# A change to a kernel

A Trainium2 kernel in Tile. Each change is traced through the code before it is run; then its result is given, and at the end why.

## The inputs

From the reference program:

~~~python
D_MODEL = 1024
BATCH = 1
SEQ = 2048
DEPTH = 1
DEC_BATCH = 1
DEC_SEQ = 32
PAST_LEN = 2048
CHUNK = 64
PAST_CHUNKS = 8
BAND = PAST_CHUNKS * CHUNK
W_LRU = D_MODEL // 2
LRU_BLOCKS = 8
LRU_BLOCK = W_LRU // LRU_BLOCKS
CONV_W = 4
RG_C = 8.0
HEAD_DIM = 64
W_ATT = D_MODEL // 2
N_HEADS = W_ATT // HEAD_DIM
MAX_REL = 256
PLE_DIM = 256
EPS = 1e-6
NEG = -1e30
IN_WIDTH = 2 * W_LRU + 4 * W_ATT
SPLITS = [W_LRU, 2 * W_LRU, 2 * W_LRU + W_ATT, 2 * W_LRU + 2 * W_ATT, 2 * W_LRU + 3 * W_ATT]
kernel_name = 'hybrid_rglru_chunkband_stream_step'
_drawn_inputs = setup_inputs
def setup_inputs(seed: int = 0) -> dict:
    key = jax.random.key(seed)
    ks = jax.random.split(key, 32)
    nrm = lambda k, s, sc: jax.random.normal(k, s, jnp.float32) * sc
    keep_s = min(BAND, PAST_LEN)
    u = jax.random.uniform(ks[20], (DEPTH, W_LRU), jnp.float32, 0.9, 0.999) ** (1.0 / RG_C)
    return {
        'x_prompt': nrm(ks[0], (BATCH, SEQ, D_MODEL), 1.0),
        'x_sample': nrm(ks[1], (DEC_BATCH, DEC_SEQ, D_MODEL), 1.0),
        'p_prompt': nrm(ks[2], (DEPTH, BATCH, SEQ, PLE_DIM), 1.0),
        'p_sample': nrm(ks[3], (DEPTH, DEC_BATCH, DEC_SEQ, PLE_DIM), 1.0),
        'cache_k': nrm(ks[4], (DEPTH, DEC_BATCH, keep_s, N_HEADS, HEAD_DIM), 1.0),
        'cache_v': nrm(ks[5], (DEPTH, DEC_BATCH, keep_s, N_HEADS, HEAD_DIM), 1.0),
        'state_conv': nrm(ks[6], (DEPTH, DEC_BATCH, CONV_W - 1, W_LRU), 1.0),
        'state_lru': nrm(ks[7], (DEPTH, DEC_BATCH, W_LRU), 0.5),
        'norm_g': 1.0 + nrm(ks[8], (DEPTH, D_MODEL), 0.01),
        'w_in': nrm(ks[9], (DEPTH, D_MODEL, IN_WIDTH), D_MODEL ** -0.5),
        'conv_w': nrm(ks[10], (DEPTH, CONV_W, W_LRU), CONV_W ** -0.5),
        'conv_b': nrm(ks[11], (DEPTH, W_LRU), 0.01),
        'gate_a_w': nrm(ks[12], (DEPTH, LRU_BLOCKS, LRU_BLOCK, LRU_BLOCK), LRU_BLOCK ** -0.5),
        'gate_a_b': nrm(ks[13], (DEPTH, W_LRU), 0.01),
        'gate_x_w': nrm(ks[14], (DEPTH, LRU_BLOCKS, LRU_BLOCK, LRU_BLOCK), LRU_BLOCK ** -0.5),
        'gate_x_b': nrm(ks[15], (DEPTH, W_LRU), 0.01),
        'lru_lambda': jnp.log(u / (1.0 - u)),
        'q_norm_g': 1.0 + nrm(ks[16], (DEPTH, HEAD_DIM), 0.01),
        'k_norm_g': 1.0 + nrm(ks[17], (DEPTH, HEAD_DIM), 0.01),
        'rel_bias': nrm(ks[18], (DEPTH, 2 * MAX_REL + 1, N_HEADS), 0.1),
        'w_out': nrm(ks[19], (DEPTH, W_LRU + W_ATT, D_MODEL), (W_LRU + W_ATT) ** -0.5),
        'ple_norm_g': 1.0 + nrm(ks[21], (DEPTH, D_MODEL), 0.01),
        'w_ple_gate': nrm(ks[22], (DEPTH, D_MODEL, D_MODEL), D_MODEL ** -0.5),
        'w_ple_proj': nrm(ks[23], (DEPTH, PLE_DIM, D_MODEL), PLE_DIM ** -0.5),
    }
def setup_inputs(seed=0):
    import zlib
    import numpy as np
    out = dict(_drawn_inputs(seed))
    spreads = {}
    factors = {'cache_k': 2.861,
     'norm_g': 5.959,
     'gate_a_b': 53.511,
     'gate_x_b': 34.258,
     'q_norm_g': 8.0,
     'k_norm_g': 5.711,
     'rel_bias': 8.0,
     'ple_norm_g': 64.0,
     'conv_b': 6.633}
    for name, (base, spread) in spreads.items():
        noise = np.random.default_rng([zlib.crc32(name.encode()), seed]).standard_normal(out[name].shape)
        drawn = base * np.exp(spread * noise) if base else spread * noise
        out[name] = __import__('jax').numpy.asarray(drawn.astype(out[name].dtype))
    for name, factor in factors.items():
        out[name] = (out[name] * factor).astype(out[name].dtype)
    return out
~~~

## The kernel

This version passes the check below. Parts that the changes do not touch are left out, as marked.

~~~python
import math
from contextlib import ExitStack, nullcontext
import concourse.bass as bass
import concourse.tile as tile
from concourse import mybir
from concourse._compat import with_exitstack
F32 = mybir.dt.float32
F16 = mybir.dt.float16
BF16 = mybir.dt.bfloat16
U32 = mybir.dt.uint32
AF = mybir.ActivationFunctionType
OP = mybir.AluOpType
AX = mybir.AxisListType
PSUM = bass.MemoryType.PSUM
DRAM = bass.MemoryType.DRAM
D = 1024
SEQ = 2048
NS = 32
NT = SEQ // 128
CW = 256
NCH = SEQ // CW
H = 8
HD = 64
EPS = 1e-6
EXPMASK = 0x7F800000
LN1024 = 10.0 * math.log(2.0)
SAMPLE = -1
LAG, SP = 5, 3
@with_exitstack
def hybrid_layer(
# ... lines 31 to 33 left out
    w_in, gate_a_w, gate_x_w, w_out, w_ple_gate, w_ple_proj,
    cols, gains, rel_bias,
    y_prompt, y_sample, out_pk, out_pv, out_sk, out_sv, out_small,
):
    nc = tc.nc
    def pool(name, bufs=1, space=None, stack=ctx, side="left"):
        kw = dict(name=name, bufs=bufs)
        if space is not DRAM:
            kw["side"] = side
        if space is not None:
            kw["space"] = space
        if space is not DRAM:
            kw["reuse_waits"] = "tile"
        return stack.enter_context(tc.tile_pool(**kw))
    cp = pool("const")
    dp = pool("dram", space=DRAM)
    sm = pool("small", bufs=2)
    col = cp.tile([128, 64], F32, name="col")
    nc.sync.dma_start(col, cols)
    gq_b = cp.tile([128, HD], F32, name="gq_b")
    gk_b = cp.tile([128, HD], F32, name="gk_b")
    G, PG, CWT, CB, BA, BX, LAM, SCV, SLR = 0, 8, 16, 32, 36, 40, 44, 48, 60
    def c1(name, n=1):
        return cp.tile([128, n], F32, name=name)
    pw = c1("pw", 8)
    nc.vector.memset(pw, -0.5)
    def floor2(dst, src):
        nc.vector.tensor_scalar(dst, src, 1e-30, None, op0=OP.max)
        nc.vector.tensor_scalar(dst.bitcast(U32), dst.bitcast(U32), EXPMASK, None, op0=OP.bitwise_and)
    ident, ones = cp.tile([128, 128], BF16, name="ident"), cp.tile([128, 128], BF16, name="ones")
    nc.vector.memset(ones, 1.0)
    nc.gpsimd.affine_select(out=ident, in_=ones, compare_op=OP.is_equal, fill=0.0, base=0, pattern=[[-1, 128]],
                            channel_multiplier=1)
    def all_max(dst, src, after=None):
        p2 = sm.tile([128, 1], F32, tag="p2", name="p2")
        floor2(p2, src)
        dg = sm.tile([128, 128], BF16, tag="dg", name="dg", bufs=1)
        nc.vector.tensor_scalar(dg, ident, p2, None, op0=OP.mult)
        ps = ps_m.tile([128, 128], F32, tag="m", name="psm")
        with tc.issue_after(after.ins) if after else nullcontext():
            nc.tensor.matmul(ps, lhsT=ones, rhs=dg, start=True, stop=True)
        nc.vector.tensor_reduce(dst, ps, axis=AX.X, op=OP.max)
    def rstd(dst, ssq, mul, add, n=1):
        R = dst.shape[0]
        nc.gpsimd.tensor_scalar(dst, ssq, mul, add, op0=OP.mult, op1=OP.add)
        nc.gpsimd.tensor_tensor(dst, dst, pw[:R, :n], op=OP.pow)
    def absmax(dst, src):
        nc.vector.tensor_reduce(dst, src, axis=AX.X if len(src.shape) == 2 else AX.XY, op=OP.max,
                                apply_absolute_value=True)
    cAf, cLf = c1("cAf", 2), c1("cLf", 2)
    gmax = c1("gmax", 2)
    gb = c1("gb", 2)
    mbL = c1("mbL", NCH + 1)
    u_q, u_k, u_v, u_g, u_pe, u_xl, u_gl = (c1(f"u{j}") for j in range(7))
    u_out, u_pg = ([c1(f"u{n}{j}") for j in range(2)] for n in ("o", "p"))
    e_q, e_k, ratC = (c1(f"e{j}") for j in range(3))
    scP, nscP, iscP, ratS, sS, mbS, mgq = (c1(f"s{j}") for j in range(7))
    gkq0, gkqP, gkS = (c1(f"gkq{j}", HD) for j in range(3))
    gqS = gkq0
    xT_s = cp.tile([128, 16, NS], F16, name="xT_s")
    hl_s = cp.tile([128, 2, 4, NS], F16, name="hl_s")
    def rows(i):
        return NS if i == SAMPLE else 128
    def spool(name, shape, dtype, sample):
        return [dp.tile(shape, dtype, name=f"{name}{t}") for t in range(NT)] + [dp.tile(sample, dtype, name=f"{name}s")]
# ... lines 99 to 101 left out
    hl_d = [dp.tile([128, 2, 4, 128], F16, name=f"hld{t}") for t in range(NT)]
    kc_d = [dp.tile([128, 2, 1024], F16, name=f"kcd{j}") for j in range(4)]
    bias_d = dp.tile([128, H, 640], F32, name="biasd")
    att_s = dp.tile([NS, 512], F32, name="attds")
    wo_d = [dp.tile([128, 8, 2, 512], F16, name=f"wod{j}") for j in range(2)]
    wg_d = [dp.tile([128, 8, 2, 512], F16, name=f"wgd{j}") for j in range(2)]
    we_d = dp.tile([128, 2, 2, 2, 512], F16, name="wed")
    def w_max(absums, after=None):
        m = sm.tile([128, 1], F32, tag="m", name="m")
        nc.vector.tensor_reduce(m, absums, axis=AX.X, op=OP.max)
        ma = sm.tile([128, 1], F32, tag="ma", name="ma")
        all_max(ma, m, after)
        return ma
    def w_factors(ma, gcol, gsrc, u, u_mul):
# ... lines 116 to 119 left out
        r = sm.tile([128, 1], F32, tag="r", name="r")
        nc.vector.reciprocal(r, ma)
        nc.vector.tensor_scalar(u, ma, u_mul / mul, None, op0=OP.mult)
        sg = sm.tile([128, 8], F32, tag="sg", name="sg")
# ... lines 124 to 128 left out
    def split(hi, lo, src, s, hi_eng="pool"):
        if hi_eng == "pool":
            nc.gpsimd.tensor_scalar(hi, src, s, 1.0, op0=OP.mult, op1=OP.mult)
        elif hi_eng == "act":
            nc.scalar.activation(hi, src, AF.Copy, scale=s)
        else:
            nc.vector.tensor_scalar(hi, src, s, None, op0=OP.mult)
        nc.vector.scalar_tensor_tensor(lo, src, s, hi, op0=OP.mult, op1=OP.subtract)
    def T(tag, shape, dtype, bufs, p):
        return p.tile(shape, dtype, tag=tag, name=tag, bufs=bufs)
    def bc(v, R, n=HD):
        return v.unsqueeze(2).to_broadcast([R, v.shape[-1], n])
    def heads(t, R):
        return t[:R].rearrange("p (h d) -> p h d", h=H)
    def gain(g, R):
        return g[:R].unsqueeze(1).to_broadcast([R, H, HD])
    def products(ps, R, l, r, first, last):
        for j, (a, e) in enumerate(((0, 0), (0, 1), (1, 0))):
            if R == NS:
                m = nc.tensor.matmul(ps[j * NS:(j + 1) * NS], lhsT=l(a), rhs=r(e), start=first, stop=last)
            else:
                m = nc.tensor.matmul(ps[:R], lhsT=l(a), rhs=r(e), start=first and j == 0, stop=last and j == 2)
        return m
    def sum3(z, ps):
        nc.scalar.activation(z[:NS], ps[:NS], AF.Copy)
        for j in range(1, 3):
            nc.vector.tensor_tensor(z[:NS], ps[j * NS:(j + 1) * NS], z[:NS], op=OP.add)
# ... lines 156 to 164 left out
    ps_x = pool("ps_x", bufs=3, space=PSUM, stack=esl)
# ... lines 166 to 171 left out
    def Tp(tag, shape, dtype=F32, bufs=1):
        return (pv if tag in ("t512", "vTo", "ga") else pr).tile(shape, dtype, tag=tag, name=tag, bufs=bufs)
    xraw, xTa, xT = {}, {}, {}
    def load_x(i):
        x = Tp("x", [128, D], F32, 1)
        nc.sync.dma_start(x[:rows(i)], x_sample[0] if i == SAMPLE else x_prompt[0, i * 128:(i + 1) * 128, :])
        xraw[i] = x
    def prep_x(i):
        R, x = rows(i), xraw.pop(i)
        xn = Tp("xn", [128, 2, D], F16)
        ssq = sm.tile([128, 1], F32, tag="ssq", name="ssq")
        nc.scalar.activation(xn[:R, 0], x[:R], AF.Square, scale=2.0 ** -8, accum_out=ssq[:R])
        rs = sm.tile([128, 1], F32, tag="rs", name="rs")
        rstd(rs[:R], ssq[:R], 2.0 ** -14, EPS * 2.0 ** -20)
        split(xn[:R, 0], xn[:R, 1], x[:R], rs[:R])
        if i == SAMPLE:
            t = xT_s
        else:
            if i % 2 == 0:
                xT[i // 2] = T("xT", [128, 2, 16, 128], F16, 2, xtp)
            t = xT[i // 2][:, i % 2]
        xTa[i] = t
        return nc.sync.dma_start_transpose(out=t, in_=xn[:R].rearrange("p a b -> p (a b)"))
    wA = {b: wp.tile([128, 8, 2, 512], F16, tag="w", name=f"wA{b}") for b in (1, 0, 2, 3)}
    wl = [wlp.tile([128, 8, 2, 512], F16, name=f"wl{j}") for j in range(2)]
    wA[4], wA[5] = wl
    uA = {0: u_q, 1: u_k, 2: u_v, 3: u_g, 4: u_xl, 5: u_gl}
    def load_w_in(b, sts):
        c0 = 1024 + b * 512 if b < 4 else (b - 4) * 512
        for j in range(4):
            d = nc.sync.dma_start(sts[j], w_in[0, j * 256:(j + 1) * 256, c0:c0 + 512].rearrange("(k p) n -> p k n", p=128))
        return d
    HACT = {1: (1, 3, 5, 7)}
    def prep_w_in(b, sts):
        a = sm.tile([128, 4], F32, tag="abs4", name="abs4")
        for j in range(4):
            junk = Tp("hlA", [128, D], BF16, 2)
            nc.scalar.activation(junk, sts[j].rearrange("p a b -> p (a b)"), AF.Abs, accum_out=a[:, j:j + 1])
        with tc.high_priority():
            ma = w_max(a)
            sg = w_factors(ma, 0, G, uA[b], 2.0 ** -10)
        w = wA[b]
        for k in range(8):
            split(w[:, k, 0], w[:, k, 1], sts[k // 2][:, k % 2], sg[:, k:k + 1],
                  "act" if k in HACT.get(b, (0, 4)) else "pool")
    pj, last_mm = {}, []
    def proj(i, b):
        R = rows(i)
        ps = ps_p.tile([128, 512], F32, tag="p", name="psp")
        for k in range(8):
            m = products(ps, R, lambda a: xTa[i][:, a * 8 + k, :R], lambda e: wA[b][:, k, e], k == 0, k == 7)
        last_mm[:] = [m]
        if i == SAMPLE:
            z = Tp("t512", [128, 512], F32, 2)
            sum3(z, ps)
            ps = z
        pj[i, b] = ps
        POST[b](i)
    def head_norm(ps, R, mul, add):
        sq = Tp("t512", [128, 512], F32, 2)
        nc.scalar.activation(sq[:R], ps[:R], AF.Square)
        ssq = sm.tile([128, H], F32, tag="ssqh", name="ssqh")
        nc.vector.tensor_reduce(ssq[:R], heads(sq, R), axis=AX.X, op=OP.add)
        f = sm.tile([128, H], F32, tag="fh", name="fh")
        rstd(f[:R], ssq[:R], mul, add[:R], H)
        return f
    def post_k(i):
# ... lines 239 to 242 left out
        if i == SAMPLE or i >= NT - 4:
            ko = Tp("t512", [128, 512], F32, 2)
            nc.gpsimd.tensor_tensor(heads(ko, R), heads(kf, R), gain(gk_b, R), op=OP.mult)
            nc.sync.dma_start(out_sk if i == SAMPLE else out_pk[(i - NT + 4) * 128:(i - NT + 5) * 128, :], ko[:R])
        nc.gpsimd.tensor_tensor(heads(kf, R), heads(kf, R), gain(gkS if i == SAMPLE else gkqP, R), op=OP.mult)
        kN = Tp("kN", [128, H, 2, HD], F16)
        nc.scalar.activation(kN[:R, :, 0], heads(kf, R), AF.Copy)
        nc.vector.tensor_tensor(kN[:R, :, 1], heads(kf, R), kN[:R, :, 0], op=OP.subtract)
        t = Tp("kTo", [128, H, 128], F16, 1)
        nc.sync.dma_start_transpose(out=t[:, :, :R], in_=kN[:R].rearrange("p a b d -> p (a b d)"))
        nc.sync.dma_start(kv_d[i][:, 0, :H * R].rearrange("p (h n) -> p h n", h=H), t[:, :, :R])
    def post_q(i):
# ... lines 255 to 258 left out
        if i == SAMPLE:
            nc.gpsimd.tensor_tensor(heads(qf, R), heads(qf, R), gain(gqS, R), op=OP.mult)
        qN = Tp("qN", [128, 2, 512], F16)
        nc.scalar.activation(qN[:R, 0], qf[:R], AF.Copy)
        nc.gpsimd.tensor_tensor(qN[:R, 1], qf[:R], qN[:R, 0], op=OP.subtract)
        t = Tp("qTo", [128, 8, 128], F16, 1)
        nc.sync.dma_start_transpose(out=t[:, :, :R], in_=qN[:R].rearrange("p a b -> p (a b)"))
        nc.sync.dma_start(q_d[i], t[:, :, :R])
    def post_v(i):
        R, ps = rows(i), pj.pop((i, 2))
        t = Tp("vTo", [128, 2, 512], F16, 2)
        nc.scalar.activation(t[:R, 0], ps[:R], AF.Copy, scale=2.0 ** -20)
        nc.vector.scalar_tensor_tensor(t[:R, 1], ps[:R], 2.0 ** -20, t[:R, 0], op0=OP.mult, op1=OP.subtract)
        if i == SAMPLE or i >= NT - 4:
            vo = Tp("t512", [128, 512], F32, 2)
            nc.scalar.activation(vo[:R], ps[:R], AF.Copy, scale=u_v[:R])
            nc.sync.dma_start(out_sv if i == SAMPLE else out_pv[(i - NT + 4) * 128:(i - NT + 5) * 128, :], vo[:R])
        nc.sync.dma_start(kv_d[i][:R, 1], t[:R].rearrange("p a b -> p (a b)"))
    def post_g(i):
        R, ps = rows(i), pj.pop((i, 3))
        sg = Tp("t512", [128, 512], F32, 2)
        nc.scalar.activation(sg[:R], ps[:R], AF.Sigmoid, scale=u_g[:R])
        t = Tp("ga", [128, 512], F32, 1)
        nc.vector.scalar_tensor_tensor(t[:R], ps[:R], u_g[:R], sg[:R], op0=OP.mult, op1=OP.mult)
        nc.sync.dma_start(ga_d[i], t[:R])
    POST = {0: post_q, 1: post_k, 2: post_v, 3: post_g}
    def stg_tile():
        return T("stg", [128, 2, 512], F32, 3, pr)
    def background():
        def load(src):
            st = stg_tile()
            nc.sync.dma_start(st, src)
            return st
        def cache(src, j):
            return src[0, 0, j * 256:(j + 1) * 256].rearrange("(t p) h d -> p t (h d)", p=128)
        def bound(src):
            m = sm.tile([128, 2], F32, tag="ckm", name="ckm")
            for j in range(2):
                st = load(cache(src, j))
                yield
                absmax(m[:, j:j + 1], st)
            nc.vector.tensor_tensor(m[:, 0:1], m[:, 0:1], m[:, 1:2], op=OP.max)
            a = sm.tile([128, 1], F32, tag="cka", name="cka")
            for _ in range(4):
                yield
            all_max(a, m[:, 0:1], last_mm[0])
            return a
        m = yield from bound(cache_k)
        absmax(mgq, gk_b)
        nc.vector.scalar_tensor_tensor(m, mgq, 8.0, m, op0=OP.mult, op1=OP.max)
        floor2(mbS, m)
        nc.vector.reciprocal(sS, mbS)
        nc.vector.tensor_scalar(sS, sS, 2.0 ** 14, None, op0=OP.mult)
        nc.vector.tensor_scalar(gkS, gk_b, sS, None, op0=OP.mult)
        absmax(mgq, gq_b)
        floor2(mgq, mgq)
        nc.vector.tensor_scalar(ratS, mbS, 2.0 ** -28, iscP, op0=OP.mult, op1=OP.mult)
        nc.vector.tensor_tensor(ratS, ratS, mgq, op=OP.mult)
        nc.vector.reciprocal(mgq, mgq)
        nc.vector.tensor_scalar(gqS, gq_b, mgq, 0.5, op0=OP.mult, op1=OP.mult)
        for j in range(2):
            st = load(cache(cache_k, j))
            yield
            for d in range(2):
                src = st[:, d].rearrange("p (h d) -> p h d", h=H)
                kN = Tp("kN", [128, H, 2, HD], F16)
                nc.scalar.activation(kN[:, :, 0], src, AF.Copy, scale=sS)
                nc.vector.scalar_tensor_tensor(kN[:, :, 1], src, sS, kN[:, :, 0], op0=OP.mult, op1=OP.subtract)
                t = Tp("kTo", [128, H, 128], F16, 1)
# ... lines 328 to 334 left out
        nc.vector.tensor_scalar(sV, sV, 2.0 ** 14, None, op0=OP.mult)
        nc.vector.reciprocal(ratC, u_v)
        nc.vector.tensor_scalar(ratC, ratC, mbV, 2.0 ** -34, op0=OP.mult, op1=OP.mult)
        for j in range(2):
            st = load(cache(cache_v, j))
            yield
            for d in range(2):
                t = Tp("vTo", [128, 2, 512], F16, 2)
                split(t[:, 0], t[:, 1], st[:, d], sV)
                nc.sync.dma_start(kc_d[2 * j + d][:, 1], t.rearrange("p a b -> p (a b)"))
                yield
        for h in range(H):
            bq = stg_tile().rearrange("p a b -> p (a b)")[:, :384]
            nc.sync.dma_start(bq, bass.AP(tensor=ext_d.tensor, offset=ext_d.offset + 511 * h, ap=[[1, 128], [1, 384]]))
            yield
            b = stg_tile().rearrange("p a b -> p (a b)")[:, :640]
            nc.gpsimd.tensor_scalar(b[:, 256:], bq[:, ::-1], iscP, 1.0, op0=OP.mult, op1=OP.mult)
            nc.scalar.activation(b[:, 0:256], b[:, 256:257].to_broadcast([128, 256]), AF.Copy)
            nc.gpsimd.memset(b[0:64, 576:640], -1e30)
            nc.gpsimd.memset(b[64:128, 0:64], -1e30)
            nc.sync.dma_start(bias_d[:, h], b)
        def block(src, dst, n):
            c = slice(n * 512, n * 512 + 512)
            return [(src[k * 256:(k + 1) * 256, c], dst[:, 2 * k:2 * k + 2], 2 * k) for k in range(4)]
        jobs = [(u_out[n], None, 0, 1.0, block(w_out[0], wo_d[n], n)) for n in range(2)]
        jobs += [(u_pg[n], 1, PG, 2.0 ** -11, block(w_ple_gate[0], wg_d[n], n)) for n in range(2)]
        jobs.append((u_pe, None, 0, 0.5, [(w_ple_proj[0, :, n * 512:(n + 1) * 512], we_d[:, n], 0) for n in range(2)]))
        for u, gcol, gsrc, um, parts in jobs:
            a = sm.tile([128, 4], F32, tag="absT", name="absT")
            def get(src):
                return load(src.rearrange("(k p) n -> p k n", p=128))
            nxt = get(parts[0][0])
            for j in range(len(parts)):
                st = nxt
                nxt = get(parts[(j + 1) % len(parts)][0])
                yield
                junk = Tp("hlA", [128, D], BF16, 2)
                nc.scalar.activation(junk, st.rearrange("p a b -> p (a b)"), AF.Abs, accum_out=a[:, j:j + 1])
            for _ in range(4):
                yield
# ... lines 375 to 377 left out
            for j, (_, dst, k0) in enumerate(parts):
                st = nxt
                if j + 1 < len(parts):
                    nxt = get(parts[j + 1][0])
                yield
                for k in range(2):
                    hl = Tp("hlA", [128, 2, 512], F16, 2)
                    s = sg[:, k0 + k:k0 + k + 1] if gcol is not None else sg[:, 0:1]
                    split(hl[:, 0], hl[:, 1], st[:, k], s)
                    nc.sync.dma_start(dst[:, k], hl)
    lt = []
    def TL(tag, shape, dtype=F32, bufs=1):
        return lt[0].tile(shape, dtype, tag=tag, name=tag, bufs=bufs)
    def TC(name, shape, dtype=F32):
        return lc.tile(shape, dtype, name=name)
    gw, gwl = (TC(n, [128, 2, 4, 128], F16) for n in ("gw", "gwl"))
    sx, bxs, cl, bnd, ug = TC("sx", [128, 4]), TC("bxs", [128, 4]), TC("cl", [128, 4]), TC("bnd", [128, 2, 4]), TC("ug", [128, 1])
    small = TC("small", [128, 32])
    def lru_factors():
        g4 = stg_tile()
        gf = g4.rearrange("p a (b c) -> p a b c", b=4)
        for o in range(2):
            for t, src in enumerate((gate_a_w, gate_x_w)):
                e = t if o == 0 else 1 - t
                for d in range(2):
                    nc.sync.dma_start(gf[d * 64:(d + 1) * 64, o, :, e * 64:(e + 1) * 64],
                                      bass.AP(tensor=src.tensor, offset=src.offset + o * 4096,
                                              ap=[[64, 64], [8192, 4], [1, 64]]))
        xb, bd, sp_q, sp_p = (TC(n, [128, 4]) for n in ("xb", "bd", "spq", "spp"))
        nc.vector.tensor_reduce(xb, col[:, SCV:SCV + 12].rearrange("p (g k) -> p g k", k=3), axis=AX.X, op=OP.max,
                                apply_absolute_value=True)
        nc.vector.tensor_scalar(bd, xb, 0.0, 2.0 ** 35, op0=OP.mult, op1=OP.add)
        nc.vector.tensor_scalar(bd, bd, u_xl, None, op0=OP.mult)
        nc.vector.tensor_tensor(xb, xb, bd, op=OP.max)
        nc.vector.tensor_reduce(bd, col[:, CWT:CWT + 16].rearrange("p (k g) -> p g k", k=4), axis=AX.X, op=OP.add,
                                apply_absolute_value=True)
        nc.vector.tensor_tensor(bd, bd, xb, op=OP.mult)
        nc.vector.scalar_tensor_tensor(xb, col[:, CB:CB + 4], -1.0, col[:, CB:CB + 4], op0=OP.mult, op1=OP.max)
        nc.vector.tensor_tensor(bd, bd, xb, op=OP.add)
        floor2(bd, bd)
        nc.vector.reciprocal(sx, bd)
        nc.vector.tensor_scalar(sx, sx, 2.0 ** 14, None, op0=OP.mult)
        for o in range(2):
            for d in range(2):
                nc.scalar.activation(bnd[d * 64:(d + 1) * 64, o], bd[o * 64:(o + 1) * 64], AF.Copy)
            nc.scalar.activation(bxs[o * 64:(o + 1) * 64], col[(1 - o) * 64:(2 - o) * 64, BX:BX + 4], AF.Copy)
            nc.vector.tensor_tensor(gf[:, o], gf[:, o], bnd[:, o].unsqueeze(2).to_broadcast([128, 4, 128]), op=OP.mult)
        gm = sm.tile([128, 1], F32, tag="mm", name="gm")
        absmax(gm, g4)
        ga_ = sm.tile([128, 1], F32, tag="mma", name="gma")
        all_max(ga_, gm, last_mm[0])
        nc.vector.tensor_scalar(ug, ga_, 2.0 ** -28, None, op0=OP.mult)
        gs = sm.tile([128, 1], F32, tag="ms", name="gs")
        nc.vector.reciprocal(gs, ga_)
        nc.vector.tensor_scalar(gs, gs, 2.0 ** 14, None, op0=OP.mult)
        split(gw, gwl, gf, gs)
        lam = col[:, LAM:LAM + 4]
        sp_y, sp_z = xb, bd
        nc.vector.scalar_tensor_tensor(sp_y, lam, -1.0, lam, op0=OP.mult, op1=OP.max)
        nc.scalar.activation(sp_y, sp_y, AF.Exp, scale=-1.0)
        nc.vector.tensor_scalar(sp_z, sp_y, 2.0, None, op0=OP.add)
        nc.vector.reciprocal(sp_z, sp_z)
        nc.vector.tensor_tensor(sp_z, sp_z, sp_y, op=OP.mult)
        nc.vector.tensor_tensor(sp_q, sp_z, sp_z, op=OP.mult)
        nc.vector.memset(sp_p, 1.0 / 19.0)
        for j in range(8, -1, -1):
            nc.vector.tensor_tensor(sp_p, sp_p, sp_q, op=OP.mult)
            nc.vector.tensor_scalar(sp_p, sp_p, 1.0 / (2 * j + 1), None, op0=OP.add)
        nc.vector.tensor_tensor(sp_p, sp_p, sp_z, op=OP.mult)
        nc.vector.tensor_scalar(sp_y, lam, -1.0, 0.0, op0=OP.mult, op1=OP.max)
        nc.vector.scalar_tensor_tensor(sp_p, sp_p, 2.0, sp_y, op0=OP.mult, op1=OP.add)
        nc.vector.tensor_scalar(cl, sp_p, -8.0, None, op0=OP.mult)
    C, hist, xs_l, hlast = {}, {}, {}, {}
    def bc4(a, n):
        return a.unsqueeze(2).to_broadcast([128, 4, n])
    def width(c):
        return NS if c == SAMPLE else CW
    def l_proj(c, g):
        n = width(c)
        pt = ps_x.tile([128, 2, CW], F32, tag="x", name="psx")
        for j in range(2):
            i = 0
            for k in range(8):
                for a, e in ((0, 0), (0, 1), (1, 0)):
                    if c == SAMPLE:
                        rhs, o = xT_s[:, e * 8 + k], pt[:, j, :n]
                    else:
                        rhs = xT[c][:, :, e * 8 + k, :]
                        o = pt[:, j].rearrange("p (a b) -> p a b", a=2)
                    m = nc.tensor.matmul(o, lhsT=wl[j][:, k, a, g * 128:(g + 1) * 128], rhs=rhs, start=i == 0, stop=i == 23)
                    i += 1
        last_mm[:] = [m]
        if g == 0:
            b = "s" if c == SAMPLE else ""
            C[c] = {k: TL(k + b, [128, 4, n if b else CW], F32, nb) for k, nb in (("i4", 1 if b else 2), ("sl4", 1 if b else 2))}
        xl = TL("xl", [128, CW + 3])
        if c == 0:
            nc.vector.memset(xl[:, 0:3], 0.0)
        elif c == SAMPLE:
            nc.vector.tensor_copy(xl[:, 0:3], col[:, SCV + 3 * g:SCV + 3 * g + 3])
        else:
            nc.vector.tensor_copy(xl[:, 0:3], hist[g])
        nc.scalar.activation(xl[:, 3:3 + n], pt[:, 0, :n], AF.Copy, scale=u_xl)
        z = C[c]["sl4"][:, g, :n]
        nc.vector.tensor_scalar(z, pt[:, 1, :n], u_gl, None, op0=OP.mult)
        hb = small[:, (16 if c == SAMPLE else 0) + 3 * g:][:, :3] if c in (SAMPLE, NCH - 1) else \
            sm.tile([128, 3], F32, tag=f"hist{g}", name=f"hist{g}")
        nc.vector.tensor_copy(hb, xl[:, n:n + 3])
        if c != SAMPLE:
            hist[g] = hb
        xc = C[c]["i4"][:, g, :n]
        nc.gpsimd.tensor_scalar(xc, xl[:, 0:n], col[:, CWT + g:CWT + g + 1], col[:, CB + g:CB + g + 1],
                                op0=OP.mult, op1=OP.add)
        for k in range(1, 4):
            nc.vector.scalar_tensor_tensor(xc, xl[:, k:k + n], col[:, CWT + 4 * k + g:CWT + 4 * k + g + 1],
                                           xc, op0=OP.mult, op1=OP.add)
    def l_split(c, g):
        n = width(c)
        xc = C[c]["i4"][:, g, :n]
        X = TL("X", [128, 2, CW], F16, 2)
        for o in range(2):
            q, w = slice(o * 64, o * 64 + 64), slice((1 - o) * 64, (2 - o) * 64)
            nc.scalar.activation(X[q, o, :n], xc[q], AF.Copy, scale=sx[q, g:g + 1])
            nc.vector.scalar_tensor_tensor(X[w, o, :n], xc[q], sx[q, g:g + 1], X[q, o, :n], op0=OP.mult,
                                           op1=OP.subtract)
        xs_l[c, g] = X
    def l_gates(c, g):
        n = width(c)
        if g == 0:
            b = "s" if c == SAMPLE else ""
            for k in ("r4", "th4", "sq4"):
                C[c][k] = TL(k + b, [128, 4, n if b else CW])
        r, xc, i = (C[c][k][:, g, :n] for k in ("r4", "i4", "th4"))
        l_split(c, g)
        X = xs_l.pop((c, g))
        pt = ps_g.tile([128, 2, CW], F32, tag="g", name="psg")
        with tc.issue_after(last_mm[0].ins):
            for o in range(2):
                for w in (gw, gwl):
                    nc.tensor.matmul(pt[:, o, :n], lhsT=w[:, o, g], rhs=X[:, o, :n], start=w is gw, stop=w is gwl)
        for o in range(2):
            q, w = slice(o * 64, o * 64 + 64), slice((1 - o) * 64, (2 - o) * 64)
            nc.scalar.activation(r[q], pt[q, o, :n], AF.Sigmoid, scale=ug[q], bias=col[q, BA + g:BA + g + 1])
            nc.scalar.activation(i[q], pt[w, o, :n], AF.Sigmoid, scale=ug[w], bias=bxs[w, g:g + 1])
        nc.gpsimd.tensor_tensor(xc, i, xc, op=OP.mult)
    def l_tail(c):
        n, t = width(c), C[c]
        r, u, th, z, sq = (t[k][:, :, :n] for k in ("r4", "i4", "th4", "sl4", "sq4"))
        nc.vector.tensor_tensor(r, r, bc4(cl, n), op=OP.mult)
        nc.scalar.activation(th, r, AF.Tanh, scale=-1.0)
        nc.scalar.activation(r, r, AF.Exp)
        nc.gpsimd.tensor_tensor(sq, r, r, op=OP.mult)
        nc.vector.scalar_tensor_tensor(th, sq, 1.0, th, op0=OP.add, op1=OP.mult)
        nc.scalar.activation(th, th, AF.Sqrt)
        nc.scalar.activation(sq, z, AF.Sigmoid)
        nc.vector.tensor_tensor(th, th, u, op=OP.mult)
        nc.gpsimd.tensor_tensor(z, z, sq, op=OP.mult)
        for g in range(4):
            init = 0.0 if c == 0 else col[:, SLR + g:SLR + g + 1] if c == SAMPLE else hlast[g]
            h = t["i4"][:, g, :n]
            nc.vector.tensor_tensor_scan(h, t["r4"][:, g, :n], th[:, g], init, op0=OP.mult, op1=OP.add)
            if c != SAMPLE:
                hlast[g] = h[:, n - 1:n]
            if c in (SAMPLE, NCH - 1):
                o = (28 if c == SAMPLE else 12) + g
                nc.vector.tensor_copy(small[:, o:o + 1], h[:, n - 1:n])
        nc.vector.tensor_tensor(z, t["i4"][:, :, :n], z, op=OP.mult)
        t["mm"] = sm.tile([128, 1], F32, tag="mm", name="mm")
        absmax(t["mm"], z)
    def l_halves(c):
        n, t = width(c), C.pop(c)
        m, mb = t["sl4"][:, :, :n], mbL[:, c % (NCH + 1):][:, :1]
        all_max(mb, t["mm"], last_mm[0])
        s = sm.tile([128, 1], F32, tag="ms", name="ms")
        nc.vector.reciprocal(s, mb)
        nc.vector.tensor_scalar(s, s, 2.0 ** 14, None, op0=OP.mult)
        if c == SAMPLE:
            split(hl_s[:, 0], hl_s[:, 1], m, s)
            return
        hl = TL("hl", [128, 2, 2, 4, 128], F16)
        m = m.rearrange("p g (t w) -> p t g w", t=2)
        for j in range(2):
            split(hl[:, j, 0], hl[:, j, 1], m[:, j], s)
            nc.sync.dma_start(hl_d[2 * c + j], hl[:, j])
    def l_steps(c):
        for g in range(5):
            if g < 4:
                l_proj(c, g)
            yield
            if g:
                l_gates(c, g - 1)
            yield
        yield
        l_tail(c)
        for _ in range(7):
            yield
        l_halves(c)
        yield
    def run(*gens):
        for g in gens:
            for _ in g:
                pass
    def staging():
        return [T("stw", [128, 2, 512], F32, 8, st0) for _ in range(4)]
    def norm_eps(u, e, m):
        nc.vector.tensor_tensor(e, u, u, op=OP.mult)
        nc.vector.reciprocal(e, e)
        nc.vector.tensor_scalar(e, e, EPS * m, None, op0=OP.mult)
    load_x(0)
    stg = {1: staging()}
    load_w_in(1, stg[1])
    nc.sync.dma_start(gq_b, bass.AP(tensor=gains.tensor, offset=gains.offset, ap=[[0, 128], [1, HD]]))
    nc.sync.dma_start(gk_b, bass.AP(tensor=gains.tensor, offset=gains.offset + HD, ap=[[0, 128], [1, HD]]))
    with tc.issue_after(prep_x(0).ins):
        load_x(1)
        stg[0] = staging()
        load_w_in(0, stg[0])
    prep_w_in(1, stg[1])
    ext = T("stw", [128, 2, 512], F32, 8, st0).rearrange("p a b -> p (a b)")[:H, :511]
    nc.sync.dma_start(ext[:, 0:384], rel_bias[:, 129:513])
    nc.vector.tensor_copy(ext[:, 384:511], ext[:, 383:384].to_broadcast([H, 127]))
    ext_d = dp.tile([H, 511], F32, name="ext_d")
    nc.sync.dma_start(ext_d, ext)
    nc.vector.tensor_tensor(gkq0, gq_b, gk_b, op=OP.mult)
    absmax(mgq, gkq0)
    mbP = c1("mbP")
    floor2(mbP, mgq)
    nc.vector.tensor_scalar(scP, mbP, 2.0 ** -26, None, op0=OP.mult)
    nc.vector.tensor_scalar(nscP, mbP, -(2.0 ** -26), None, op0=OP.mult)
    nc.vector.reciprocal(iscP, mbP)
    nc.vector.tensor_scalar(gkqP, gkq0, iscP, 2.0 ** 11, op0=OP.mult, op1=OP.mult)
    nc.vector.tensor_scalar(iscP, iscP, 2.0 ** 26, None, op0=OP.mult)
    norm_eps(u_k, e_k, 1.0)
    later = wl[1].rearrange("p k a n -> p (k a n)").bitcast(F32).rearrange("p (j k n) -> p j k n", j=4, k=2)
    stg[2] = [later[:, j] for j in range(4)]
    load_w_in(2, stg[2])
    proj(0, 1)
    prep_x(1)
    load_x(2)
    prep_w_in(0, stg[0])
    norm_eps(u_q, e_q, 2.0 ** -24)
    proj(1, 1)
    stg[4] = staging()
    load_w_in(4, stg[4])
    proj(0, 0)
    proj(1, 0)
    prep_x(2)
    load_x(3)
    prep_w_in(2, stg[2])
    proj(2, 1)
    stg[5] = staging()
    load_w_in(5, stg[5])
    proj(0, 2)
    proj(2, 0)
    prep_x(3)
    prep_w_in(4, stg[4])
    proj(1, 2)
    proj(2, 2)
    stg[3] = staging()
    load_w_in(3, stg[3])
    prep_w_in(5, stg[5])
    proj(3, 1)
    lru_factors()
    es_lt = es0.pop_all()
    proj(3, 0)
    prep_w_in(3, stg[3])
    es_lt.close()
    lt.append(pool("lt", stack=esl))
    ls = l_steps(0)
    for i, b in ((3, 2), (0, 3), (1, 3), (2, 3), (3, 3)):
        next(ls)
        proj(i, b)
        next(ls)
    lp = None
    bg = background()
    def x_pair(n, c):
        if n == 1:
            load_x(2 * c)
        elif n == 4:
            prep_x(2 * c)
            load_x(2 * c + 1)
        elif n == 6:
            prep_x(2 * c + 1)
# ... lines 661 to 663 left out
    prep_x(5)
    lss = l_steps(SAMPLE)
    for c in range(2, NCH - 2):
        steps = [(i, b) for i in (2 * c, 2 * c + 1) for b in (1, 0, 2, 3)]
        lp, ls = ls, l_steps(c - 1)
        for n, (i, b) in enumerate(steps):
            next(ls, None)
            proj(i, b)
            next(ls, None)
            next(lp, None)
            if c == 2:
                next(lp, None)
            next(bg, None)
            next(bg, None)
            if c == SP and n == 0:
                load_x(SAMPLE)
                prep_x(SAMPLE)
            if c == SP and 4 <= n < 8:
                proj(SAMPLE, (1, 0, 2, 3)[n - 4])
            if c == SP + 1:
                next(lss, None)
                next(lss, None)
            x_pair(n, c + 1)
    c = NCH - 2
    def dense(lp, ls, steps):
        for t in steps:
            next(ls, None)
            if t is not None:
                proj(*t)
            next(ls, None)
            next(lp, None)
    lp, ls = ls, l_steps(c - 1)
    dense(lp, ls, ((12, 1), (12, 0), (13, 1), (13, 0)))
    for _ in bg:
        pass
    for _ in lss:
        pass
    load_x(2 * c + 2)
    prep_x(2 * c + 2)
    load_x(2 * c + 3)
    prep_x(2 * c + 3)
    for g in (lp, ls):
        next(g, None)
        next(g, None)
    lp, ls = ls, l_steps(c)
    dense(lp, ls, ((12, 2), None, (13, 2), None, (14, 1)))
    lp2, lp, ls = lp, ls, l_steps(c + 1)
    next(lp)
    next(lp)
    dense(lp2, ls, (None, (14, 0), None, (15, 1), None))
    run(lp2)
    next(ls)
    next(ls)
    proj(15, 0)
    run(lp)
    for j in range(2):
        nc.vector.tensor_scalar(cAf[:, j:j + 1], u_v, u_out[j], 2.0 ** 6, op0=OP.mult, op1=OP.mult)
        nc.vector.tensor_scalar(cLf[:, j:j + 1], u_out[j], 2.0 ** -14, None, op0=OP.mult)
    def load_w(src, name):
        t = wp.tile([128, 8, 2, 512], F16, tag="w", name=name)
        for k in range(0, 8, 2):
            nc.sync.dma_start(t[:, k:k + 2], src[:, k:k + 2])
        return t
    esp.close()
    proj(14, 2)
    proj(15, 2)
    run(ls)
    nc.sync.dma_start(out_small, small)
    esl.close()
    rest = [(12, 3), (13, 3), (14, 3), (15, 3)]
    bp = pool("bias")
    at = pool("at")
    ch = pool("ch")
    ao = pool("ao")
    ps_s = pool("ps_s", bufs=2, space=PSUM)
    ps_o = pool("ps_o", bufs=1, space=PSUM)
    units, acc, sums = {}, {}, {}
    kv, qT, sgT = {}, {}, {}
    def load_kv(key):
        t = kv[key] = T("kv", [128, 2, 1024], F16, 6, at)
        src = kc_d[key[1]] if isinstance(key, tuple) else kv_d[key]
        if key == SAMPLE:
            nc.sync.dma_start(t[:, 0, :H * NS], src[:, 0, :H * NS])
            nc.sync.dma_start(t[:NS, 1], src[:NS, 1])
        else:
            nc.sync.dma_start(t, src)
    def k_of(key):
        return kv[key][:, 0, :H * (NS if key == SAMPLE else 128)].rearrange("p (h n) -> p h n", h=H)
    def v_of(key):
        return kv[key][:, 1].rearrange("p (e n) -> p e n", e=2)
    def load_q(i):
        t = T("qT", [128, 2, 8, 128], F16, 2, at)
        for r in range(2):
            if i == SAMPLE:
                for e in range(2):
                    nc.sync.dma_start(t[r * 64:(r + 1) * 64, e, :, :NS], q_d[i][e * 64:(e + 1) * 64])
            else:
                nc.sync.dma_start(t[r * 64:(r + 1) * 64], q_d[i].rearrange("(e d) j n -> d e j n", e=2))
        qT[i] = t
    def load_sg(i):
        sgT[i] = T("ga", [128, 512], F32, 1, ao)
        nc.sync.dma_start(sgT[i][:rows(i)], ga_d[i])
# ... lines 766 to 772 left out
    def keys_of(i):
        if i == SAMPLE:
            return [(("c", j), 128) for j in range(4)] + [(SAMPLE, NS)]
        return [(j, 128) for j in range(max(0, i - 4), i + 1)]
    def s_bias(u):
        S = T("S", [128, 640], F32, 3, ch)
        for j in range(4):
            nc.sync.dma_start(S[j * NS:(j + 1) * NS, :512 + NS], bias_d[:NS, 2 * j + u, :512 + NS])
        return S
    def unit_heads(i):
        m = {SAMPLE: 4, 1: 2}.get(i, 1)
        return [tuple(u + p + 2 * j for j in range(m)) for u in range(0, H, 2 * m) for p in range(2)]
    def unit_parts(i, u):
        hs, W = unit_heads(i)[u], 128 * (min(i, 4) + 1)
        if i == SAMPLE:
            return [(h, NS, slice(j * NS, (j + 1) * NS), 0) for j, h in enumerate(hs)], 512 + NS, 640
        return [(h, 128, slice(0, 128), j * W) for j, h in enumerate(hs)], W, W * len(hs)
    def u_scores(i, u):
        ks = keys_of(i)
        ps = ps_s.tile([128, 640], F32, tag="s", name="pss")
        q = qT[i]
        parts, W, WP = unit_parts(i, u)
        for together in [parts] if i == SAMPLE else [[p] for p in parts]:
            for j, (key, n) in enumerate(ks):
                k = k_of(key)
                for a in range(2):
                    for h, R, rw, c0 in together:
                        c = slice(c0 + j * 128, c0 + j * 128 + n)
                        last_mm[0] = nc.tensor.matmul(ps[rw, c], lhsT=q[:, h % 2, a * 4 + h // 2, :R], rhs=k[:, h, :n],
                                         start=a == 0, stop=a == 1)
        m = 1 if i == SAMPLE else len(parts)
        mx = sm.tile([128, m], F32, tag=f"mx{m}", name="mx", bufs=3)
        if i == SAMPLE:
            S = biasS[u]
            nc.vector.scalar_tensor_tensor(S[:, :W], ps[:, :W], ratS, S[:, :W], op0=OP.mult, op1=OP.add)
            nc.vector.tensor_reduce(mx, S[:, :W], axis=AX.X, op=OP.max)
        else:
            S = T("S", [128, 640], F32, 3, ch)
            for j, (h, _, _, c0) in enumerate(parts):
                nc.vector.tensor_tensor_reduce(out=S[:, c0:c0 + W], in0=ps[:, c0:c0 + W], in1=bias[:, h, 640 - W:],
                                               op0=OP.add, op1=OP.max, scale=1.0, scalar=-3e38, accum_out=mx[:, j:j + 1])
        nb = sm.tile([128, m], F32, tag=f"nb{m}", name="nb", bufs=3)
        nc.vector.tensor_scalar(nb, mx, nscP, LN1024, op0=OP.mult, op1=OP.add)
        for j in range(m):
            e, c0 = (u, 0) if i == SAMPLE else parts[j][0::3]
            nc.scalar.activation(S[:, c0:c0 + W], S[:, c0:c0 + W], AF.Exp, bias=nb[:, j:j + 1], scale=scP,
                                 accum_out=sums[i][:, e:e + 1])
        units[i, u] = S
    def u_split(i, u):
        P = units[i, u]
        parts, W, WP = unit_parts(i, u)
        W = W if i == SAMPLE else WP
        hl = T("Phl", [128, 1280], F16, 3, ch)
        v = hl[:, :2 * WP].rearrange("p (a b) -> p a b", a=2)
        if W < WP:
            nc.gpsimd.memset(v[:, :, W:], 0.0)
        if u % 2:
            nc.gpsimd.tensor_scalar(v[:, 0, :W], P[:, :W], 1.0, 1.0, op0=OP.mult, op1=OP.mult)
        else:
            nc.scalar.activation(v[:, 0, :W], P[:, :W], AF.Copy)
# ... lines 833 to 836 left out
    def u_pv(i, u):
        t, ks = units.pop((i, u)), keys_of(i)
        nk = len(ks)
        parts, _, WP = unit_parts(i, u)
        if u == 0:
            acc[i] = ps_o.tile([128, 512], F32, tag="o", name="pso")
            if i == SAMPLE:
                acc["cache"] = ps.tile([128, 512], F32, tag="o", name="psc")
# ... lines 845 to 855 left out
    def halves(src, R, mb, tag, W, p, bufs):
        m = sm.tile([128, 1], F32, tag="hm", name="hm")
        absmax(m[:R], src[:R])
        floor2(mb[:R], m[:R])
        r = sm.tile([128, 1], F32, tag="hr", name="hr")
        nc.vector.reciprocal(r[:R], mb[:R])
        nc.vector.tensor_scalar(r[:R], r[:R], 2.0 ** 14, None, op0=OP.mult)
        n = T(f"{tag}n", [128, 2 * W], F16, 1, p)
        split(n[:R, :W], n[:R, W:], src[:R], r[:R])
        t = T(f"{tag}T", [128, W // 64, 128], F16, bufs, p)
        nc.sync.dma_start_transpose(out=t[:, :, :R], in_=n[:R])
        return t
    S = {}
    def a_out(i):
        R, o = rows(i), acc.pop(i)
        f = sm.tile([128, H], F32, tag="fo", name="fo")
# ... lines 872 to 876 left out
            nc.vector.scalar_tensor_tensor(a2, acc.pop("cache")[:, :2 * HD], ratC, a2, op0=OP.mult, op1=OP.add)
# ... lines 878 to 886 left out
        mb = sm.tile([128, 1], F32, tag="amb", name="amb", bufs=4)
        S[i] = {"A": halves(at_, R, mb, "A", 512, ao, 2), "mb": mb}
    def o_load(i):
# ... lines 890 to 900 left out
        mb = sm.tile([128, 1], F32, tag="pmb", name="pmb")
        s["pT"] = halves(p, R, mb, "p", 256, ot, 2)
        cP = sm.tile([128, 1], F32, tag="cP", name="cP", bufs=3)
        nc.vector.tensor_scalar(cP[:R], mb[:R], u_pe[:R], 2.0 ** -14, op0=OP.mult, op1=OP.mult)
        s["cP"] = cP
    def o_out(i):
# ... lines 907 to 909 left out
        cA = sm.tile([128, 2, 2], F32, tag="cA", name="cA")
# ... lines 911 to 913 left out
        for j in (1, 0):
            for half in range(2):
                w = wO[f"o{half}"]
                c = slice(half * 512, half * 512 + 512)
                pt = ps.tile([128, 512], F32, tag="o", name="psu")
# ... lines 919 to 926 left out
                if half == 1 and j == 0:
                    hn = T("hn", [128, 2, D], F16, 1, ot)
                    ssq = sm.tile([128, 1], F32, tag="ssq", name="ssq")
                    nc.scalar.activation(hn[:R, 0], h[:R], AF.Square, scale=2.0 ** -8, accum_out=ssq[:R])
                    rs = sm.tile([128, 1], F32, tag="rs", name="rs")
# ... lines 932 to 937 left out
    def o_gate(i):
        R, s = rows(i), S.pop(("o", i))
        end = i == SAMPLE
        for c0, W in ((0, 512), (512, 512)):
            half, c, o = c0 // 512, slice(c0, c0 + W), slice(c0 % 512, c0 % 512 + W)
            pg = ps.tile([128, 512], F32, tag="o", name="psg")
            pp = ps.tile([128, 512], F32, tag="o", name="pse")
# ... lines 945 to 978 left out
    slots = [(i, u) for i in range(NT) for u in range(len(unit_heads(i)))]
    pv_q, prev_u, fl = [], None, None
    def flush_pv(n):
        i, u = pv_q.pop(0)
        u_pv(i, u)
        if u + 1 == len(unit_heads(i)):
            a_out(i)
            done.append(n)
            if i != SAMPLE:
                load_sg(order[i + 1])
    load_sg(0)
    for n, (i, u) in enumerate(slots):
        nu = len(unit_heads(i))
        if u == 0:
            sums[i] = sm.tile([128, H], F32, tag="sums", name="sums")
# ... lines 994 to 1004 left out
        elif fl is None:
# ... lines 1006 to 1011 left out
            wE = wgp.tile([128, 2, 2, 2, 512], F16, name="wE")
# ... lines 1013 to 1036 left out
    sums[SAMPLE] = sm.tile([128, H], F32, tag="sums", name="sums")
    for _ in range(4):
# ... lines 1039 to 1043 left out
    for _ in range(4):
# ... lines 1045 to 1047 left out
    for _ in fl:
# ... lines 1049 to 1051 left out
    def cols(a, n):
        return np.ascontiguousarray(np.asarray(a).reshape(n, -1, 128).transpose(2, 0, 1).reshape(128, -1))
# ... lines 1054 to 1064 left out
_OUTS = [(1, 2048, 1024), (1, 32, 1024), (512, 512), (512, 512), (32, 512), (32, 512), (128, 32)]
def kernel(**inputs):
# ... lines 1067 to 1073 left out
    for name, a in _layout(inputs).items():
        arrays[f"in_{name}_dram"] = a
        args.append(nc.dram_tensor(f"in_{name}_dram", a.shape, _mybir.dt.from_np(a.dtype), kind="ExternalInput").ap())
    for i, shape in enumerate(_OUTS):
        args.append(nc.dram_tensor(f"out_{i}_dram", shape, _mybir.dt.float32, kind="ExternalOutput").ap())
# ... lines 1079 to 1081 left out
    yp, ys, pk, pv, sk, sv, small = (r.results[0][f"out_{i}_dram"] for i in range(len(_OUTS)))
    def conv(c0):
        return _np.ascontiguousarray(small[:, c0:c0 + 12].reshape(128, 4, 3).transpose(2, 1, 0).reshape(1, 1, 3, 512))
    def lru(c0):
        return _np.ascontiguousarray(small[:, c0:c0 + 4].T.reshape(1, 1, 512))
# ... lines 1087 to 1089 left out
~~~

## The check

Each version is built for the chip and then run in the instruction-level simulator with its race detector on. The run must end, and the outputs must be finite and agree with the reference within bounds. A version can fail by a data race, a semaphore race, a deadlock, NaN or inf, wrong values, a read of memory that it has not written, or a refusal by the build. The simulator fills memory that was never written with NaN and refuses most reads of bytes that still belong to an earlier tile. Tile gives a tile its slot at its first write; tiles of one tag take their slots in the order in which the code first writes them, while other ready work may be reordered; a deadlock over slots is found when the kernel is built. The race detector takes semaphore waits and drains, with what follows from them, as order. Queue order serves between TensorE's matmuls and transposes, except in the row-tile case below; on another engine it does not order a compute instruction's write after an earlier compute instruction's read, whatever the distance. It also counts as data races, when nothing orders them, two engines on one PSUM bank and 32-partition quadrant, reads included; two matmuls from different row tiles of one tiling mode into one bank and quadrant; and two Pool instructions in which different Q7 cores both read or both write the same 16 partitions, the cores being counted from each operand's start partition. A wait on an engine's compute instruction covers its earlier compute instructions. Most reads of SBUF or PSUM bytes last written under another tensor's name are refused, padding included.

## Change 1, to the kernel above

~~~diff
--- before.py
+++ after.py
@@ -52,6 +52,8 @@
     nc.sync.dma_start(col, cols)
     gq_b = cp.tile([128, HD], F32, name="gq_b")
     gk_b = cp.tile([128, HD], F32, name="gk_b")
+    nc.sync.dma_start(gq_b, bass.AP(tensor=gains.tensor, offset=gains.offset, ap=[[0, 128], [1, HD]]))
+    nc.sync.dma_start(gk_b, bass.AP(tensor=gains.tensor, offset=gains.offset + HD, ap=[[0, 128], [1, HD]]))
     G, PG, CWT, CB, BA, BX, LAM, SCV, SLR = 0, 8, 16, 32, 36, 40, 44, 48, 60
     def c1(name, n=1):
         return cp.tile([128, n], F32, name=name)
@@ -294,7 +296,8 @@
         def bound(src):
             m = sm.tile([128, 2], F32, tag="ckm", name="ckm")
             for j in range(2):
-                st = load(cache(src, j))
+                with tc.issue_after(last_w.ins):
+                    st = load(cache(src, j))
                 yield
                 absmax(m[:, j:j + 1], st)
             nc.vector.tensor_tensor(m[:, 0:1], m[:, 0:1], m[:, 1:2], op=OP.max)
@@ -479,7 +482,7 @@
             nc.vector.tensor_copy(xl[:, 0:3], hist[g])
         nc.scalar.activation(xl[:, 3:3 + n], pt[:, 0, :n], AF.Copy, scale=u_xl)
         z = C[c]["sl4"][:, g, :n]
-        nc.vector.tensor_scalar(z, pt[:, 1, :n], u_gl, None, op0=OP.mult)
+        nc.scalar.activation(z, pt[:, 1, :n], AF.Copy, scale=u_gl)
         hb = small[:, (16 if c == SAMPLE else 0) + 3 * g:][:, :3] if c in (SAMPLE, NCH - 1) else \
             sm.tile([128, 3], F32, tag=f"hist{g}", name=f"hist{g}")
         nc.vector.tensor_copy(hb, xl[:, n:n + 3])
@@ -491,10 +494,11 @@
         for k in range(1, 4):
             nc.vector.scalar_tensor_tensor(xc, xl[:, k:k + n], col[:, CWT + 4 * k + g:CWT + 4 * k + g + 1],
                                            xc, op0=OP.mult, op1=OP.add)
+        l_split(c, g)
     def l_split(c, g):
         n = width(c)
         xc = C[c]["i4"][:, g, :n]
-        X = TL("X", [128, 2, CW], F16, 2)
+        X = TL("X", [128, 2, CW], F16, 3)
         for o in range(2):
             q, w = slice(o * 64, o * 64 + 64), slice((1 - o) * 64, (2 - o) * 64)
             nc.scalar.activation(X[q, o, :n], xc[q], AF.Copy, scale=sx[q, g:g + 1])
@@ -508,7 +512,6 @@
             for k in ("r4", "th4", "sq4"):
                 C[c][k] = TL(k + b, [128, 4, n if b else CW])
         r, xc, i = (C[c][k][:, g, :n] for k in ("r4", "i4", "th4"))
-        l_split(c, g)
         X = xs_l.pop((c, g))
         pt = ps_g.tile([128, 2, CW], F32, tag="g", name="psg")
         with tc.issue_after(last_mm[0].ins):
@@ -525,8 +528,8 @@
         r, u, th, z, sq = (t[k][:, :, :n] for k in ("r4", "i4", "th4", "sl4", "sq4"))
         nc.vector.tensor_tensor(r, r, bc4(cl, n), op=OP.mult)
         nc.scalar.activation(th, r, AF.Tanh, scale=-1.0)
+        nc.scalar.activation(sq, r, AF.Exp, scale=2.0)
         nc.scalar.activation(r, r, AF.Exp)
-        nc.gpsimd.tensor_tensor(sq, r, r, op=OP.mult)
         nc.vector.scalar_tensor_tensor(th, sq, 1.0, th, op0=OP.add, op1=OP.mult)
         nc.scalar.activation(th, th, AF.Sqrt)
         nc.scalar.activation(sq, z, AF.Sigmoid)
@@ -558,7 +561,7 @@
         m = m.rearrange("p g (t w) -> p t g w", t=2)
         for j in range(2):
             split(hl[:, j, 0], hl[:, j, 1], m[:, j], s)
-            nc.sync.dma_start(hl_d[2 * c + j], hl[:, j])
+            (nc.scalar if c == NCH - 1 else nc.sync).dma_start(hl_d[2 * c + j], hl[:, j])
     def l_steps(c):
         for g in range(5):
             if g < 4:
@@ -586,12 +589,13 @@
     load_x(0)
     stg = {1: staging()}
     load_w_in(1, stg[1])
-    nc.sync.dma_start(gq_b, bass.AP(tensor=gains.tensor, offset=gains.offset, ap=[[0, 128], [1, HD]]))
-    nc.sync.dma_start(gk_b, bass.AP(tensor=gains.tensor, offset=gains.offset + HD, ap=[[0, 128], [1, HD]]))
     with tc.issue_after(prep_x(0).ins):
         load_x(1)
         stg[0] = staging()
         load_w_in(0, stg[0])
+        later = wl[1].rearrange("p k a n -> p (k a n)").bitcast(F32).rearrange("p (j k n) -> p j k n", j=4, k=2)
+        stg[2] = [later[:, j] for j in range(4)]
+        load_w_in(2, stg[2])
     prep_w_in(1, stg[1])
     ext = T("stw", [128, 2, 512], F32, 8, st0).rearrange("p a b -> p (a b)")[:H, :511]
     nc.sync.dma_start(ext[:, 0:384], rel_bias[:, 129:513])
@@ -608,9 +612,6 @@
     nc.vector.tensor_scalar(gkqP, gkq0, iscP, 2.0 ** 11, op0=OP.mult, op1=OP.mult)
     nc.vector.tensor_scalar(iscP, iscP, 2.0 ** 26, None, op0=OP.mult)
     norm_eps(u_k, e_k, 1.0)
-    later = wl[1].rearrange("p k a n -> p (k a n)").bitcast(F32).rearrange("p (j k n) -> p j k n", j=4, k=2)
-    stg[2] = [later[:, j] for j in range(4)]
-    load_w_in(2, stg[2])
     proj(0, 1)
     prep_x(1)
     load_x(2)
@@ -634,10 +635,11 @@
     proj(1, 2)
     proj(2, 2)
     stg[3] = staging()
-    load_w_in(3, stg[3])
+    last_w = load_w_in(3, stg[3])
     prep_w_in(5, stg[5])
     proj(3, 1)
-    lru_factors()
+    with tc.issue_after(last_w.ins):
+        lru_factors()
     es_lt = es0.pop_all()
     proj(3, 0)
     prep_w_in(3, stg[3])
@@ -673,8 +675,8 @@
             next(lp, None)
             if c == 2:
                 next(lp, None)
-            next(bg, None)
-            next(bg, None)
+            for _ in range(3):
+                next(bg, None)
             if c == SP and n == 0:
                 load_x(SAMPLE)
                 prep_x(SAMPLE)
@@ -706,15 +708,14 @@
         next(g, None)
         next(g, None)
     lp, ls = ls, l_steps(c)
-    dense(lp, ls, ((12, 2), None, (13, 2), None, (14, 1)))
-    lp2, lp, ls = lp, ls, l_steps(c + 1)
+    dense(lp, ls, ((12, 2), None, (14, 1), (14, 0), None))
+    run(lp)
+    lp, ls = ls, l_steps(c + 1)
     next(lp)
     next(lp)
-    dense(lp2, ls, (None, (14, 0), None, (15, 1), None))
-    run(lp2)
+    dense(lp, ls, ((15, 1), None, (15, 0), None, (13, 2)))
     next(ls)
     next(ls)
-    proj(15, 0)
     run(lp)
     for j in range(2):
         nc.vector.tensor_scalar(cAf[:, j:j + 1], u_v, u_out[j], 2.0 ** 6, op0=OP.mult, op1=OP.mult)
@@ -727,10 +728,11 @@
     esp.close()
     proj(14, 2)
     proj(15, 2)
+    proj(12, 3)
     run(ls)
-    nc.sync.dma_start(out_small, small)
+    nc.scalar.dma_start(out_small, small)
     esl.close()
-    rest = [(12, 3), (13, 3), (14, 3), (15, 3)]
+    rest = [(13, 3), (14, 3), (15, 3)]
     bp = pool("bias")
     at = pool("at")
     ch = pool("ch")
~~~

### Trace

1. The hunks in order:
- The `gq_b` and `gk_b` loads move up to where the tiles are made.
- `bound` wraps its load in `issue_after(last_w.ins)`.
- `z` moves from VectorE to ScalarE (PSUM tag `x`, half 1).
- `l_split` moves from `l_gates` to the end of `l_proj`; tag `X` goes from 2 to 3 slots.
- `sq` becomes `Exp(2r)` on ScalarE, ahead of the in-place `Exp(r)`.
- The `hl_d` stores of chunk 7 and `out_small` move to the ACT queue.
- `load_w_in(2)` moves up, staged in `wl[1]`.
- `last_w` is bound, and `lru_factors` runs under it.
- `bg` advances three times a step.
- The tail projections are reordered, and `(12, 3)` leaves `rest`.

2. Gains. The two DMAs write whole [128, 64] tiles from `gains`, a kernel argument. Their first reader is `nc.vector.tensor_tensor(gkq0, gq_b, gk_b...)`, much later. The bytes are written under the same names, so this closes.

3. Is `last_w` bound when used? `load_w_in` ends in `return d`, the fourth DMA. `background()` is a generator, and its first `next(bg` comes after the assignment. The `with` in `bound` closes before the `yield`, so no foreign instruction is caught in it.

4. Can the edge to `last_w` form a cycle? The `stw` ring of 8 is written as stg1 0-3, stg0 4-7, ext 8, stg4 9-12, stg5 13-16, stg3 17-20. Tile 20 needs tile 12, which `prep_w_in(4, ...)` frees, traced earlier. `prep_w_in(4)` needs nothing from `lru_factors`. Inside `lru_factors`, only the sync DMAs gain the edge. The nested matmul edge concerns TensorE and points at an older matmul. No cycle.

5. Early `load_w_in(2)`. It writes `wl[1]`: 4 × 2 × 512 × 4 = 16384 bytes, exactly [8, 2, 512] F16. The readers are `prep_w_in(2)`, then `prep_w_in(5)` overwrites it as `wA[5]`. Nothing else touches `wl[1]` between. It is issued behind `prep_x(0)`, whose transpose needs only x. The transposes stay on SP alone, and a transpose next to ordinary DMAs needs nothing.

6. `z` on ScalarE. The source is `pt[:, 1, :n]` in PSUM, the scale `u_gl` is [128, 1] fp32, and the output is fp32 SBUF. The Trainium skill's ScalarE page gives func(scale·in + bias) with per-partition pointers and PSUM operands, so it is legal. Both readers of the bank are now on one engine, which removes a cross-engine pairing.

7. `l_split` earlier. It reads `xc` after the fourth convolution tap, and `sx` comes from `lru_factors`, traced before `l_steps(0)`. The gate multiply `tensor_tensor(xc, i, xc...)` still follows, so X holds the same values. `xs_l[c, g]` is set in `l_proj(g)` and popped in `l_gates(g)` two yields later. Indices 0..3 are all popped by next 10.

8. Do three X slots suffice? With one generator: X0, X1, gates 0, X2, so at most 2 live. With c=4, `l_steps(3)` and `lss` interleave.
- n=0: X(3,0), X(S,0).
- n=1: X(3,1) makes three live; gates(3,0) frees one; X(S,1) takes it; gates(S,0) frees one.
- n=2: X(3,2) takes that one, gates(3,1) frees, X(S,2) fits.
- n=3 repeats this; n=4 only drains.
The maximum is 3, exactly the ring, and each release is traced before the next claim. With 2 slots X(3,1) would precede every release; the new count covers it.

9. Space. X adds 2 × 256 × 2 = 1024 bytes. `lt`: `i4`/`sl4` 16384, `r4`/`th4`/`sq4` 12288, sample forms 2560, `xl` 1056, X 3072, `hl` 4096, giving 39456. Others: about 4576 const, 2560 small, 32768 `wl`, 10240 `pv`, 4512 `lc`. `w` at four slots would be 65536, `xT` 16384, and `pr` 32768 visible plus up to 4096 for the hidden `kf`/`qf`. The total is near 212896 against about 208 KiB. The `w` count and the `kf`/`qf` tags are left out, so the sum is an estimate, and it leaves some risk.

10. `l_tail`. `r` holds log a. `Exp(scale=2.0)` gives a², the former `r*r`. It is traced before `activation(r, r, AF.Exp)`, so it reads the old `r`, and Tile orders the write after that read, as for the Tanh read. `sq4` has its tile and is next read by the `scalar_tensor_tensor`. The exp error of about 165 ulp is near 2e-5 relative at most, on 1 + a²; the tanh factor still carries the cancellation.

11. ACT-queue DMAs. These are plain fp32 and F16 copies, SBUF to DRAM, allowed from ACT. `hl_d` entries are Tile DRAM tiles, so the later load waits on completion. `small` columns 0-15 are filled by chunk 7 and 16-31 by SAMPLE; `lss` is drained earlier and `l_tail(7)` has run. `esl.close()` comes after the DMA.

12. `bg` three times. Live `stg` tiles are at most two (`st` and `nxt`, or `bq` and `b`) in a ring of three, with no other user then. `kN` and `kTo` are written and consumed between the printed yields. The segments are the same, only denser; part of the generator is left out.

13. Tail. Entering, `l_steps(5)` stands at next 10. The five-step dense takes `l_steps(6)` to 10 and chunk 5 to 15, with `l_tail(5)` at next 12. Does gates(6,0), traced just before `l_tail(5)`, jam the single `r4` slot? `l_tail(5)` does not depend on gates(6,0), and on ScalarE and VectorE it may be scheduled ahead, so the release can come. `run(lp)` then does halves(5). `l_tail(6)` precedes the chunk 7 dense; two more nexts give `l_tail(7)`; `run(lp)` does halves(6). `i4`/`sl4` rings of 2: chunk 7 takes chunk 5's slots, now wholly traced. `hlast` from chunk 6 is still held for `l_tail(7)`.

14. Projections of 12..15: b=1 and b=0 all four, before `esp.close()`; b=2 gives 12, 13, then 14, 15; b=3 gives 12, then 13, 14, 15 in `rest`. None is lost or doubled. `xT[6]` and `xT[7]` fill the two slots and stay. `proj(12, 3)` after `esp.close()` uses `t512` and `ga` from `pv`, which `rest` used even later. How `rest` is consumed is left out.

15. No printed line yields a fault. The riskiest access is the third live X while SAMPLE interleaves, closed by `TL("X", [128, 2, CW], F16, 3)` with gates(3, g-1) before X(S, g). The remaining doubt is SBUF space and the hidden consumption of `rest`. The forecast is a pass.

Verdict before the run: it passes the check (chance of passing: 82 in 100).

### Result

The version passed the check. It also gave the right result on a Trainium2 chip.

## Why change 1 passed

A near version deadlocked:

~~~text
DeadlockException: Deadlock detected!
Tile sl4_6166 (needed by I-6170, InstActivation from kernel.py::485) is waiting for a slot of tag 'sl4' (without tag= or offset=, a tile's tag is its name) of pool 'lt' (bufs=2); all of that tag's slots are held by sl4_5194, sl4_5717.
Tile dg_6570 (needed by I-6571, InstTensorScalarPtr from kernel.py::73) is waiting for a slot of tag 'dg' (without tag= or offset=, a tile's tag is its name) of pool 'small' (bufs=1); all of that tag's slots are held by dg_6490.
Tile psx_6414 (needed by I-6415, InstMatmult from kernel.py::470) is waiting for a slot of tag 'x' of pool 'ps_x' (bufs=3); all of that tag's slots are held by psx_6116, psx_6225, psx_6301.
[cut]
~~~

From that version to this one:

~~~diff
--- before.py
+++ after.py
@@ -710,12 +710,15 @@
     lp, ls = ls, l_steps(c)
     dense(lp, ls, ((12, 2), None, (14, 1), (14, 0), None))
-    lp2, lp, ls = lp, ls, l_steps(c + 1)
+    run(lp)
+    lp, ls = ls, l_steps(c + 1)
     next(lp)
     next(lp)
-    dense(lp2, ls, ((15, 1), None, (15, 0), None, (13, 2)))
-    run(lp2)
+    dense(lp, ls, ((15, 1), None, (15, 0), None, (13, 2)))
     next(ls)
     next(ls)
     run(lp)
+    for j in range(2):
+        nc.vector.tensor_scalar(cAf[:, j:j + 1], u_v, u_out[j], 2.0 ** 6, op0=OP.mult, op1=OP.mult)
+        nc.vector.tensor_scalar(cLf[:, j:j + 1], u_out[j], 2.0 ** -14, None, op0=OP.mult)
     def load_w(src, name):
         t = wp.tile([128, 8, 2, 512], F16, tag="w", name=name)
~~~

The delicate place is `l_halves(5)`, the last reader of chunk 5's `sl4`. That ring has two slots, so chunk 7's first `z` write needs `l_halves(5)` to finish. Here `run(lp)` traces it before `l_steps(c + 1)` starts, and the latest matmul it follows is that of `proj(14, 0)`.

In the near version chunk 5 entered the second dense at next 15 and reached `l_halves(5)` (next 19) in trip 4. That trip's projection is `None`, so `last_mm` was `l_proj(7, 3)`'s, and `all_max(mb, t["mm"], last_mm[0])` put chunk 5's matmul behind it.

The message fits, with likely owners:
- `psx_6414` is `l_proj(7, 3)`'s. It waits for a `ps_x` slot held by groups 0 to 2.
- Group 0's is freed by I-6170, which needs `sl4_6166`.
- Both `sl4` slots are chunks 5 and 6, and chunk 5's waits for `l_halves(5)`.
- `dg_6490` is likely `l_halves(5)`'s, held by the blocked matmul; `dg_6570` is likely `l_halves(6)`'s.

The earlier passing kernel had the same late `l_halves(5)`, but its trip 4 held `(15, 1)`, so `last_mm` pointed at a `ps_p` matmul outside this loop. The deciding rule, slots held until their readers can run plus the `issue_after` edge, comes from the code and the message.

The trace in hindsight. The forecast was right. Step 13 decided it: its counts 10, 15 and 12 recount correctly, and "chunk 7 takes chunk 5's slots, now wholly traced" is the real protection. It did not follow `last_mm` into `all_max`, and step 15 named X as the riskiest access instead.

Step 7 is false in "two yields later": `l_proj(g)` is next 2g+1 and `l_gates(g)` next 2g+4, so three yields lie between. Step 8's maximum of 3 live X tiles still recounts.

The pass settles the doubts about space in step 9 (212896 bytes of about 208 KiB, an estimate with left-out tags) and about `rest` in step 14. Step 12 also rested partly on left-out generator lines.

To carry over. When interleaved generators or projections are reordered, find for each ring's last reader which matmul `last_mm` names at that moment, and check that this matmul does not itself wait, through PSUM slots, for the ring slot that the reader frees.
